# A change to a kernel

A Trainium2 kernel in Tile for eight cores. Each change is traced through the code before it is run; then its result is given, and at the end why.

## The inputs

From the reference program:

~~~python
D_MODEL = 1024
BATCH = 1
SEQ = 2048
DEPTH = 1
CHUNK = 64
N_MEM = 256
HEAD_DIM = 64
N_Q_HEADS = 8
N_KV_HEADS = 2
Q_PER_KV = N_Q_HEADS // N_KV_HEADS
WINDOW = 128
WINDOW_CHUNKS = WINDOW // CHUNK
ATTN_WIDTH = N_Q_HEADS * HEAD_DIM
KV_WIDTH = N_KV_HEADS * HEAD_DIM
POOL_WINDOWS = (2, 4, 8, 16)
POOL_GROUPS = len(POOL_WINDOWS)
POOL_WIDTH = D_MODEL // 2
POOL_GROUP_DIM = POOL_WIDTH // POOL_GROUPS
N_X_HEADS = 4
X_HEAD_DIM = D_MODEL // 8
X_WIDTH = N_X_HEADS * X_HEAD_DIM
N_BRANCHES = 3
IN_WIDTH = ATTN_WIDTH + 2 * KV_WIDTH + POOL_WIDTH + X_WIDTH
D_FF = 4 * D_MODEL
EPS = 1e-6
NEG_INF = -1e30
kernel_name = "gated_hybrid_window_pool_memory_block"
_drawn_inputs = setup_float32
def setup_float32(seed: int = 0) -> dict:
    key = jax.random.key(0)
    ks = jax.random.split(key, 20)
    f32 = jnp.float32
    def nrm(k, shape, fan_in):
        return jax.random.normal(k, shape, f32) * (fan_in ** -0.5)
    def gain(k, shape):
        return 1.0 + 0.02 * jax.random.normal(k, shape, f32)
    return {
        "x": jax.random.normal(ks[0], (BATCH, SEQ, D_MODEL), f32),
        "mem": jax.random.normal(ks[1], (BATCH, N_MEM, D_MODEL), f32),
        "norm_mix_g": gain(ks[2], (DEPTH, D_MODEL)),
        "norm_mem_g": gain(ks[3], (DEPTH, D_MODEL)),
        "w_in": nrm(ks[4], (DEPTH, D_MODEL, IN_WIDTH), D_MODEL),
        "attn_sinks": 0.5 * jax.random.normal(ks[5], (DEPTH, N_Q_HEADS), f32),
        "w_pool": nrm(ks[6], (DEPTH, POOL_GROUPS, POOL_GROUP_DIM, POOL_GROUP_DIM), POOL_GROUP_DIM),
        "pool_scale": gain(ks[7], (DEPTH, POOL_WIDTH)),
        "w_mem_kv": nrm(ks[8], (DEPTH, D_MODEL, 2 * X_WIDTH), D_MODEL),
        "w_branch_attn": nrm(ks[9], (DEPTH, ATTN_WIDTH, D_MODEL), ATTN_WIDTH),
        "w_branch_pool": nrm(ks[10], (DEPTH, POOL_WIDTH, D_MODEL), POOL_WIDTH),
        "w_branch_mem": nrm(ks[11], (DEPTH, X_WIDTH, D_MODEL), X_WIDTH),
        "w_gate": nrm(ks[12], (DEPTH, D_MODEL, N_BRANCHES * D_MODEL), D_MODEL),
        "b_gate": 0.02 * jax.random.normal(ks[13], (DEPTH, N_BRANCHES * D_MODEL), f32),
        "w_out": nrm(ks[14], (DEPTH, D_MODEL, D_MODEL), D_MODEL),
        "norm_mlp_g": gain(ks[15], (DEPTH, D_MODEL)),
        "w_up": nrm(ks[16], (DEPTH, D_MODEL, D_FF), D_MODEL),
        "w_down": nrm(ks[17], (DEPTH, D_FF, D_MODEL), D_FF),
        "norm_final_g": gain(ks[18], (D_MODEL,)),
    }
def setup_float32(seed=0):
    import zlib
    import numpy as np
    out = dict(_drawn_inputs(seed))
    spreads = {}
    factors = {'norm_mix_g': 5.168,
     'norm_mem_g': 8.0,
     'attn_sinks': 8.0,
     'pool_scale': 17.467,
     'b_gate': 8.0,
     'norm_mlp_g': 14.234,
     'norm_final_g': 8.449}
    for name, (base, spread) in spreads.items():
        noise = np.random.default_rng([zlib.crc32(name.encode()), seed]).standard_normal(out[name].shape)
        drawn = base * np.exp(spread * noise) if base else spread * noise
        out[name] = __import__('jax').numpy.asarray(drawn.astype(out[name].dtype))
    for name, factor in factors.items():
        out[name] = (out[name] * factor).astype(out[name].dtype)
    return out
def setup_inputs():
    return {k: jnp.asarray(v).astype(jnp.bfloat16) for k, v in setup_float32(0).items()}
~~~

## The kernel

This version passes the check below.

~~~python
import numpy as np
import concourse.bass as bass
import concourse.tile as tile
from concourse import mybir
F32 = mybir.dt.float32
BF = mybir.dt.bfloat16
AF = mybir.ActivationFunctionType
OP = mybir.AluOpType
AX = mybir.AxisListType
NCORE = 8
EPS = 1e-6
ALL = ("core_a", "core_b", "hbm")
def input_shard_spec():
    return {"w_mem_kv": (None, None, ALL)}
def _alibi_table():
    t = np.zeros((128, 2, 2, 128), np.float32)
    q = np.arange(64)[:, None]
    k = np.arange(128)[None, :]
    dist = np.abs(q + 64 - k).astype(np.float32)
    for g in range(2):
        for jp in range(2):
            for jj in range(2):
                head = g * 4 + jp * 2 + jj
                t[jj * 64:(jj + 1) * 64, g, jp, :] = -(2.0 ** -(head + 1)) * dist
    return t.reshape(128, 512)
def _core_table():
    t = np.zeros((NCORE, 128, 68), np.float32)
    for c in range(NCORE):
        t[c, :, 0] = 0.0 if c == 0 else 1.0
        t[c, :, 1] = -1e30 if c == 0 else 0.0
        t[c, :, 2] = -0.5
        for gi, w in enumerate((2, 4, 8, 16)):
            for j in range(16):
                cnt = min(w, c * 256 + j + 1)
                t[c, :, 4 + gi * 16 + j] = 1.0 / cnt
    return t
def kernel(tc, ins, outs):
    nc = tc.nc
    out = outs[0]
    x = ins["x"][0]
    mem = ins["mem"][0]
    pid = nc.sync.partition_id()
    alibi_d = nc.inline_tensor(_alibi_table(), name="alibi_tab")
    core_d = nc.inline_tensor(_core_table(), name="core_tab")
    ident_d = nc.inline_tensor(np.eye(128, dtype=np.float32), name="ident_tab")
    from contextlib import ExitStack
    with ExitStack() as es:
        cp = es.enter_context(tc.tile_pool(name="const", bufs=1))
        wp = es.enter_context(tc.tile_pool(name="w", bufs=8))
        ap_ = es.enter_context(tc.tile_pool(name="act", bufs=1))
        tp = es.enter_context(tc.tile_pool(name="tmp", bufs=3))
        ees = ExitStack()
        pp = es.enter_context(tc.tile_pool(name="ps", bufs=8, space=bass.MemoryType.PSUM))
        ep = ees.enter_context(tc.tile_pool(name="early", bufs=1))
        def psf():
            return pp.tile([128, 512], F32, name="ps", tag="ps")
        def psb():
            return pp.tile([128, 1024], BF, name="psb", tag="ps")
        xm = []
        core = cp.tile([128, 68], F32, name="core")
        for rb in range(2):
            t = ap_.tile([128, 1024], BF, name=f"xm{rb}")
            nc.sync.dma_start(out=t[:], in_=x[bass.ds(pid * 256 + rb * 128, 128), :])
            xm.append(t)
        xh = ep.tile([64, 1024], BF, name="xh")
        nc.sync.dma_start(out=xh[:], in_=x[bass.ds(((pid * 4 + 31) % 32) * 64, 64), :])
        nc.sync.dma_start(out=core[:], in_=core_d[bass.ds(pid, 1), :, :].rearrange("o p f -> (o p) f"))
        identf = cp.tile([128, 128], F32, name="identf")
        nc.scalar.dma_start(out=identf[:], in_=ident_d[:, :])
        vst = cp.tile([52, 128], BF, name="vst")
        for nm, r0, n in (("norm_mix_g", 0, 8), ("norm_mem_g", 8, 8), ("norm_mlp_g", 16, 8), ("b_gate", 24, 24), ("pool_scale", 48, 4)):
            nc.scalar.dma_start(out=vst[r0:r0 + n, :], in_=ins[nm].rearrange("o (k p) -> (o k) p", p=128))
        def wtile(src_ap, kk, cols):
            t = wp.tile([128, 8 * 512], BF, name="w", tag="w")
            v = t[:, :kk * cols].rearrange("p (k c) -> p k c", k=kk)
            nc.sync.dma_start(out=v, in_=src_ap.rearrange("(k p) c -> p k c", p=128))
            return v
        w_in = ins["w_in"][0]
        wkv = wtile(w_in[:, 512:768], 8, 256)
        wq = wtile(w_in[:, 0:512], 8, 512)
        memt = []
        for i in range(2):
            t = ep.tile([128, 1024], BF, name=f"mem{i}")
            nc.sync.dma_start(out=t[:], in_=mem[i * 128:(i + 1) * 128, :])
            memt.append(t)
        wmk = wtile(ins["w_mem_kv"][0], 8, 128)
        wu = wtile(w_in[:, 768:1280], 8, 512)
        wqx = wtile(w_in[:, 1280:1792], 8, 512)
        alibi = cp.tile([128, 512], F32, name="alibi")
        nc.scalar.dma_start(out=alibi[:], in_=alibi_d[:, :])
        sinkt = cp.tile([128, 4], BF, name="sinkt")
        sk = ins["attn_sinks"][0].rearrange("(a b) -> a b", b=2)
        for jj in range(2):
            src = sk[:, jj:jj + 1].rearrange("a b -> b a")
            nc.scalar.dma_start(out=sinkt[jj * 64:(jj + 1) * 64, :], in_=src.to_broadcast([64, 4]))
        wpool = cp.tile([128, 4, 128], BF, name="wpool")
        nc.scalar.dma_start(out=wpool[:], in_=ins["w_pool"][0].rearrange("g c d -> c g d"))
        gfin = cp.tile([128, 1024], BF, name="gfin")
        nc.scalar.dma_start(out=gfin[:], in_=ins["norm_final_g"].rearrange("(o d) -> o d", o=1).to_broadcast([128, 1024]))
        ident = cp.tile([128, 128], BF, name="ident")
        nc.vector.tensor_copy(ident[:], identf[:])
        vp = psb()
        nc.tensor.transpose(vp[:, :52], vst[:], ident[:52, :52])
        vec = cp.tile([128, 52], F32, name="vec")
        nc.vector.tensor_copy(vec[:], vp[:, :52])
        bgh = cp.tile([128, 24], F32, name="bgh")
        nc.vector.tensor_scalar(bgh[:], vec[:, 24:48], 0.5, None, OP.mult)
        g_mix, g_mem, g_mlp, pscale = vec[:, 0:8], vec[:, 8:16], vec[:, 16:24], vec[:, 48:52]
        mhalf = core[:, 2:3]
        def rstd_of(ss, rows, name, mask=None):
            v = tp.tile([128, 1], F32, name="rs_v", tag="rs_v")
            nc.vector.tensor_scalar(v[:rows, :], ss, 1.0 / 1024, EPS, OP.mult, OP.add)
            r = tp.tile([128, 1], F32, name="rs_r", tag="rs_r")
            nc.gpsimd.tensor_tensor(r[:rows, :], v[:rows, :], mhalf[:rows, :], OP.pow)
            if mask is not None:
                nc.vector.tensor_tensor(r[:rows, :], r[:rows, :], mask, OP.mult)
            return r
        def norm_T(src, rows, g, dst, mask=None):
            junk = tp.tile([128, 1024], BF, name="junk", tag="junk")
            ss = tp.tile([128, 1], F32, name="ss", tag="ss")
            nc.scalar.activation(junk[:rows, :], src, AF.Square, accum_out=ss[:rows, :])
            r = rstd_of(ss[:rows, :], rows, "r", mask)
            hn = tp.tile([128, 1024], BF, name="hn", tag="hn")
            nc.vector.tensor_scalar(hn[:rows, :], src, r[:rows, :], None, OP.mult)
            p = psb().rearrange("p (k r) -> p k r", k=8)
            for kt in range(8):
                nc.tensor.transpose(p[:, kt, :rows], hn[:rows, kt * 128:(kt + 1) * 128], ident[:rows, :rows])
            nc.vector.tensor_tensor(dst, p[:, :, :rows], g[:, :, None].to_broadcast([128, 8, rows]), OP.mult)
        hT = ap_.tile([128, 8, 320], BF, name="hT")
        norm_T(xm[0][:], 128, g_mix, hT[:, :, 64:192])
        norm_T(xm[1][:], 128, g_mix, hT[:, :, 192:320])
        norm_T(xh[:], 64, g_mix, hT[:, :, 0:64], mask=core[:64, 0:1])
        def mm8(ps, w, cols, rhs):
            for kt in range(8):
                nc.tensor.matmul(ps, w[:, kt, cols], rhs[:, kt, :], start=kt == 0, stop=kt == 7)
        kT = ep.tile([128, 320], BF, name="kT")
        vT = ep.tile([128, 320], BF, name="vT")
        for i, dst in enumerate((kT, vT)):
            p = psf()
            mm8(p[:, :320], wkv, slice(i * 128, (i + 1) * 128), hT)
            nc.scalar.copy(dst[:], p[:, :320])
        V = ep.tile([128, 4, 128], BF, name="V")
        p = psb()
        for n in range(4):
            nc.tensor.transpose(p[:, n * 128:(n + 1) * 128], vT[:, n * 64:n * 64 + 128], ident[:])
        nc.scalar.copy(V[:].rearrange("p n d -> p (n d)"), p[:, :512])
        hM = hT[:, :, 64:320]
        qT = ep.tile([128, 4, 4, 64], BF, name="qT")
        wqp = ep.tile([128, 4, 8, 128], BF, name="wqp")
        for g in range(2):
            for j in range(4):
                nc.any.tensor_copy(wqp[:, j, :, g * 64:(g + 1) * 64], wq[:, :, g * 256 + j * 64:g * 256 + (j + 1) * 64])
        for j in range(4):
            p = psf()
            for kt in range(8):
                nc.tensor.matmul(p[:, :256], wqp[:, j, kt, :], hM[:, kt, :], start=kt == 0, stop=kt == 7)
            nc.scalar.copy(qT[:, :, j, :], p[:, :256].rearrange("p (n q) -> p n q", n=4))
        memT = ep.tile([128, 8, 256], BF, name="memT")
        for i in range(2):
            norm_T(memt[i][:], 128, g_mem, memT[:, :, i * 128:(i + 1) * 128])
        mine = ep.tile([128, 256], BF, name="mine")
        p = psf()
        mm8(p[:, :256], wmk, slice(0, 128), memT)
        nc.vector.tensor_copy(mine[:], p[:, :256])
        mkv = ep.tile([128, 8, 256], BF, name="mkv")
        with tc.collective(replica_groups=[list(range(8))], shared_outs=[mkv[:]], sems=1) as cc:
            (recv,) = cc.sems
            cc.remote_dma_broadcast_einops(mkv[:], mine[:], remote_sem=recv, repeat="R p f -> S p R f")
            cc.wait_inc(recv, 16, acquire=[mkv[:]])
        uT = ep.tile([128, 4, 272], F32, name="uT")
        for gi in range(4):
            p = psf()
            mm8(p[:, :272], wu, slice(gi * 128, (gi + 1) * 128), hT[:, :, 48:320])
            nc.scalar.copy(uT[:, gi, :], p[:, :272])
        qxT = ep.tile([128, 4, 256], BF, name="qxT")
        for h in range(4):
            p = psf()
            mm8(p[:, :256], wqx, slice(h * 128, (h + 1) * 128), hM)
            nc.scalar.copy(qxT[:, h, :], p[:, :256])
        biasA = cp.tile([128, 2, 512], F32, name="biasA")
        al3 = alibi[:].rearrange("p (g f) -> p g f", g=2)
        for nn in range(2):
            nc.gpsimd.tensor_copy(biasA[:, :, nn * 256:(nn + 1) * 256], al3)
        bm = biasA[:].rearrange("p g (n j k) -> p g n j k", n=2, j=2)[:, :, 0, :, 0:64]
        for g in range(2):
            nc.vector.tensor_scalar(bm[:, g], bm[:, g], core[:, 1:2], None, OP.add)
        sinkb = cp.tile([128, 2, 2, 2], F32, name="sinkb")
        for nn in range(2):
            nc.vector.tensor_copy(sinkb[:, :, nn, :], sinkt[:].rearrange("p (g j) -> p g j", g=2))
        PT = ep.tile([128, 2, 4, 256], BF, name="PT")
        for npair in range(2):
            sps = [psf(), psf()]
            for nn in range(2):
                n = npair * 2 + nn
                for jp in range(2):
                    for g in range(2):
                        nc.tensor.matmul(
                            sps[g][:, (nn * 2 + jp) * 128:(nn * 2 + jp + 1) * 128],
                            qT[g * 64:(g + 1) * 64, n, 2 * jp:2 * jp + 2, :],
                            kT[g * 64:(g + 1) * 64, n * 64:n * 64 + 128], start=True, stop=True)
            for g in range(2):
                s = tp.tile([128, 512], F32, name="s", tag="s")
                if npair == 0:
                    in1 = biasA[:, g, :]
                    nc.vector.scalar_tensor_tensor(s[:], sps[g][:], 0.125, in1, OP.mult, OP.add)
                else:
                    in1 = al3[:, g, None, :].to_broadcast([128, 2, 256])
                    nc.vector.scalar_tensor_tensor(
                        s[:].rearrange("p (n f) -> p n f", n=2), sps[g][:].rearrange("p (n f) -> p n f", n=2),
                        0.125, in1, OP.mult, OP.add)
                s3 = s[:].rearrange("p (b k) -> p b k", b=4)
                mx = tp.tile([128, 4], F32, name="mx", tag="mx")
                nc.vector.tensor_reduce(mx[:], s3, AX.X, OP.max)
                skb = sinkb[:, g].rearrange("p n j -> p (n j)")
                nc.vector.tensor_tensor(mx[:], mx[:], skb, OP.max)
                nmx = tp.tile([128, 4], F32, name="nmx", tag="nmx")
                nc.vector.tensor_scalar(nmx[:], mx[:], -1.0, None, OP.mult)
                es_ = tp.tile([128, 4], F32, name="es_", tag="es_")
                nc.vector.tensor_tensor(es_[:], skb, mx[:], OP.subtract)
                nc.scalar.activation(es_[:], es_[:], AF.Exp)
                e = tp.tile([128, 512], F32, name="e", tag="e")
                sm = tp.tile([128, 4], F32, name="sm", tag="sm")
                for b in range(4):
                    nc.scalar.activation(e[:, b * 128:(b + 1) * 128], s3[:, b, :], AF.Exp, bias=nmx[:, b:b + 1], accum_out=sm[:, b:b + 1])
                nc.vector.tensor_tensor(sm[:], sm[:], es_[:], OP.add)
                nc.vector.reciprocal(sm[:], sm[:])
                pr = tp.tile([128, 512], BF, name="pr", tag="pr")
                nc.gpsimd.tensor_tensor(pr[:].rearrange("p (b k) -> p b k", b=4), e[:].rearrange("p (b k) -> p b k", b=4),
                                        sm[:, :, None].to_broadcast([128, 4, 128]), OP.mult)
                p = psb()
                for b in range(4):
                    nc.tensor.transpose(p[:, b * 128:(b + 1) * 128], pr[:, b * 128:(b + 1) * 128], ident[:])
                nc.vector.tensor_copy(PT[:, g, npair * 2:npair * 2 + 2, :].rearrange("p n f -> p (n f)"), p[:, :512])
        yaT = ep.tile([128, 4, 256], BF, name="yaT")
        for npair in range(2):
            p = psf()
            for nn in range(2):
                n = npair * 2 + nn
                for g in range(2):
                    nc.tensor.matmul(p[g * 64:(g + 1) * 64, nn * 256:(nn + 1) * 256], V[:, n, g * 64:(g + 1) * 64],
                                     PT[:, g, n, :], start=True, stop=True)
            for nn in range(2):
                n = npair * 2 + nn
                nc.vector.tensor_copy(yaT[:, :, n * 64:(n + 1) * 64], p[:, nn * 256:(nn + 1) * 256].rearrange("p (j q) -> p j q", j=4))
        ypT = ep.tile([128, 4, 256], BF, name="ypT")
        for gi in range(4):
            cur = uT[:, gi, :]
            w = 1
            for _ in range(gi + 1):
                nx = tp.tile([128, 272], F32, name="sw", tag="sw")
                lo = 2 * w - 1
                nc.gpsimd.tensor_tensor(nx[:, lo:], cur[:, lo:], cur[:, lo - w:272 - w], OP.add)
                cur = nx[:]
                w *= 2
            pl = tp.tile([128, 256], BF, name="pl", tag="pl")
            nc.vector.scalar_tensor_tensor(pl[:, 16:], cur[:, 32:272], 1.0 / w, uT[:, gi, 32:272], OP.mult, OP.subtract)
            fx = tp.tile([128, 16], F32, name="fx", tag="fx")
            nc.vector.tensor_tensor(fx[:], cur[:, 16:32], core[:, 4 + gi * 16:20 + gi * 16], OP.mult)
            nc.vector.tensor_tensor(pl[:, :16], fx[:], uT[:, gi, 16:32], OP.subtract)
            p = psf()
            nc.tensor.matmul(p[:, :256], wpool[:, gi, :], pl[:], start=True, stop=True)
            nc.scalar.activation(ypT[:, gi, :], p[:, :256], AF.Copy, scale=pscale[:, gi:gi + 1])
        mv = ep.tile([128, 2, 4, 128], BF, name="mv")
        for kb in range(2):
            p = psb()
            for h in range(4):
                nc.tensor.transpose(p[:, h * 128:(h + 1) * 128], mkv[:, 4 + h, kb * 128:(kb + 1) * 128], ident[:])
            nc.vector.tensor_copy(mv[:, kb].rearrange("p h d -> p (h d)"), p[:, :512])
        sc = 128.0 ** -0.5
        ymT = ep.tile([128, 4, 256], BF, name="ymT")
        for h in range(4):
            ps_ = psf()
            for qb in range(2):
                nc.tensor.matmul(ps_[:, qb * 256:(qb + 1) * 256], qxT[:, h, qb * 128:(qb + 1) * 128], mkv[:, h, :], start=True, stop=True)
            mx = tp.tile([128, 2], F32, name="mmx", tag="mmx")
            nc.vector.tensor_reduce(mx[:], ps_[:].rearrange("p (b k) -> p b k", b=2), AX.X, OP.max)
            nc.vector.tensor_scalar(mx[:], mx[:], -sc, None, OP.mult)
            e = tp.tile([128, 512], F32, name="e", tag="e")
            sm = tp.tile([128, 2], F32, name="msm", tag="msm")
            for qb in range(2):
                nc.scalar.activation(e[:, qb * 256:(qb + 1) * 256], ps_[:, qb * 256:(qb + 1) * 256], AF.Exp,
                                     bias=mx[:, qb:qb + 1], scale=sc, accum_out=sm[:, qb:qb + 1])
            nc.vector.reciprocal(sm[:], sm[:])
            pr = tp.tile([128, 512], BF, name="pr", tag="pr")
            for qb in range(2):
                nc.vector.tensor_scalar(pr[:, qb * 256:(qb + 1) * 256], e[:, qb * 256:(qb + 1) * 256], sm[:, qb:qb + 1], None, OP.mult)
            p = psb()
            p3 = p[:, :512].rearrange("p (k q) -> p k q", k=2)
            for kb in range(2):
                for qb in range(2):
                    nc.tensor.transpose(p3[:, kb, qb * 128:(qb + 1) * 128], pr[:, qb * 256 + kb * 128:qb * 256 + (kb + 1) * 128], ident[:])
            mpt = tp.tile([128, 512], BF, name="mpt", tag="mpt")
            nc.vector.tensor_copy(mpt[:], p[:, :512])
            p = psf()
            for kb in range(2):
                nc.tensor.matmul(p[:, :256], mv[:, kb, h, :], mpt[:, kb * 256:(kb + 1) * 256], start=kb == 0, stop=kb == 1)
            nc.scalar.copy(ymT[:, h, :], p[:, :256])
        w_gate = ins["w_gate"][0]
        wb_src = [ins["w_branch_attn"][0], ins["w_branch_pool"][0], ins["w_branch_mem"][0]]
        wg = {}
        for b in range(3):
            wg[b, 0] = wtile(w_gate[:, b * 1024:b * 1024 + 512], 8, 512)
        ta = wp.tile([128, 8 * 512], BF, name="w", tag="w")
        tav = ta[:].rearrange("p (k c) -> p k c", k=4)
        for g in range(2):
            nc.sync.dma_start(out=tav[g * 64:(g + 1) * 64], in_=wb_src[0][g * 256:(g + 1) * 256, :].rearrange("(j d) c -> d j c", d=64))
        wb = [tav, wtile(wb_src[1], 4, 1024), wtile(wb_src[2], 4, 1024)]
        for b in range(3):
            wg[b, 1] = wtile(w_gate[:, b * 1024 + 512:(b + 1) * 1024], 8, 512)
        ys = [yaT, ypT, ymT]
        mT = ap_.tile([128, 8, 256], BF, name="mT")
        for c in range(8):
            prods = []
            for b in range(3):
                p = psf()
                mm8(p[:, :256], wg[b, c // 4], slice((c % 4) * 128, (c % 4 + 1) * 128), hM)
                gt = tp.tile([128, 256], F32, name="gt", tag="gt", bufs=6)
                nc.scalar.activation(gt[:], p[:, :256], AF.Tanh, bias=bgh[:, b * 8 + c:b * 8 + c + 1], scale=0.5)
                p2 = psf()
                for kt in range(4):
                    nc.tensor.matmul(p2[:, :256], wb[b][:, kt, c * 128:(c + 1) * 128], ys[b][:, kt, :], start=kt == 0, stop=kt == 3)
                pd = tp.tile([128, 256], F32, name="pd", tag="pd", bufs=6)
                nc.vector.scalar_tensor_tensor(pd[:], gt[:], 1.0, p2[:, :256], OP.add, OP.mult)
                prods.append(pd)
            nc.gpsimd.tensor_tensor(prods[0][:], prods[0][:], prods[1][:], OP.add)
            nc.gpsimd.tensor_tensor(mT[:, c, :], prods[0][:], prods[2][:], OP.add)
        w_out = ins["w_out"][0]
        wo = [wtile(w_out[:, ch * 512:(ch + 1) * 512], 8, 512) for ch in range(2)]
        hmT = ap_.tile([128, 8, 256], BF, name="hmT")
        x2 = [ap_.tile([128, 1024], F32, name=f"x2_{rb}") for rb in range(2)]
        for rb in range(2):
            for ch in range(2):
                p = psf()
                for kt in range(8):
                    nc.tensor.matmul(p[:], mT[:, kt, rb * 128:(rb + 1) * 128], wo[ch][:, kt, :], start=kt == 0, stop=kt == 7)
                cs = slice(ch * 512, (ch + 1) * 512)
                nc.vector.scalar_tensor_tensor(x2[rb][:, cs], p[:], 0.5, xm[rb][:, cs], OP.mult, OP.add)
            norm_T(x2[rb][:], 128, g_mlp, hmT[:, :, rb * 128:(rb + 1) * 128])
        ees.close()
        lp = es.enter_context(tc.tile_pool(name="late", bufs=1, reuse_waits="tile"))
        w_up, w_down = ins["w_up"][0], ins["w_down"][0]
        upT = lp.tile([128, 32, 256], BF, name="upT")
        for fc in range(8):
            wu_ = wtile(w_up[:, fc * 512:(fc + 1) * 512], 8, 512)
            for fp in range(2):
                p = psf()
                for f in range(2):
                    mm8(p[:, f * 256:(f + 1) * 256], wu_, slice((fp * 2 + f) * 128, (fp * 2 + f + 1) * 128), hmT)
                r = tp.tile([128, 512], F32, name="r", tag="s")
                nc.vector.tensor_scalar(r[:], p[:], 0.0, None, OP.max)
                f0 = fc * 4 + fp * 2
                nc.scalar.activation(upT[:, f0:f0 + 2, :].rearrange("p f r -> p (f r)"), r[:], AF.Square)
        wd = [wtile(w_down[i * 512:(i + 1) * 512, :], 4, 1024) for i in range(8)]
        for rb in range(2):
            pd = [psf(), psf()]
            for f in range(32):
                for ch in range(2):
                    nc.tensor.matmul(pd[ch][:], upT[:, f, rb * 128:(rb + 1) * 128], wd[f // 4][:, f % 4, ch * 512:(ch + 1) * 512],
                                     start=f == 0, stop=f == 31)
            ss = tp.tile([128, 2], F32, name="ss2", tag="ss2")
            for ch in range(2):
                cs = slice(ch * 512, (ch + 1) * 512)
                nc.vector.tensor_tensor(x2[rb][:, cs], pd[ch][:], x2[rb][:, cs], OP.add)
                junk = tp.tile([128, 1024], BF, name="junk", tag="junk")
                nc.scalar.activation(junk[:, cs], x2[rb][:, cs], AF.Square, accum_out=ss[:, ch:ch + 1])
            nc.vector.tensor_tensor(ss[:, 0:1], ss[:, 0:1], ss[:, 1:2], OP.add)
            r = rstd_of(ss[:, 0:1], 128, "rf")
            o = ap_.tile([128, 1024], BF, name=f"o{rb}")
            nc.vector.scalar_tensor_tensor(o[:], x2[rb][:], r[:], gfin[:], OP.mult, OP.mult)
            every = lp.tile([128, 8, 1024], BF, name=f"every{rb}")
            with tc.collective(replica_groups=[list(range(8))], shared_outs=[every[:]], sems=1) as cc:
                (recv,) = cc.sems
                cc.remote_dma_broadcast_einops(every[:], o[:], remote_sem=recv, repeat="R p f -> S p R f")
                cc.wait_inc(recv, 16, acquire=[every[:]])
            nc.sync.dma_start(out=out[0].rearrange("(r b p) d -> b p r d", r=8, b=2)[rb], in_=every[:])
~~~

## The check

Each version is built for the chip and then run in the instruction-level simulator with its race detector on. The run must end, and the outputs must be finite and agree with the reference within bounds. A version can fail by a data race, a semaphore race, a deadlock, NaN or inf, wrong values, a read of memory that it has not written, or a refusal by the build. The simulator fills memory that was never written with NaN and refuses most reads of bytes that still belong to an earlier tile. Tile gives a tile its slot at its first write; tiles of one tag take their slots in the order in which the code first writes them, while other ready work may be reordered; a deadlock over slots is found when the kernel is built.

## Change 1, to the kernel above

~~~diff
--- before.py
+++ after.py
@@ -17,11 +17,11 @@
     q = np.arange(64)[:, None]
     k = np.arange(128)[None, :]
     dist = np.abs(q + 64 - k).astype(np.float32)
-    for g in range(2):
-        for jp in range(2):
-            for jj in range(2):
-                head = g * 4 + jp * 2 + jj
-                t[jj * 64:(jj + 1) * 64, g, jp, :] = -(2.0 ** -(head + 1)) * dist
+    for hp in range(2):
+        for g in range(2):
+            for tt in range(2):
+                head = g * 4 + tt * 2 + hp
+                t[tt * 64:(tt + 1) * 64, hp, g, :] = -(2.0 ** -(head + 1)) * dist
     return t.reshape(128, 512)
 def _core_table():
     t = np.zeros((NCORE, 128, 68), np.float32)
@@ -46,16 +46,16 @@
     from contextlib import ExitStack
     with ExitStack() as es:
         cp = es.enter_context(tc.tile_pool(name="const", bufs=1))
-        wp = es.enter_context(tc.tile_pool(name="w", bufs=8))
+        wp = es.enter_context(tc.tile_pool(name="w", bufs=10))
         ap_ = es.enter_context(tc.tile_pool(name="act", bufs=1))
-        tp = es.enter_context(tc.tile_pool(name="tmp", bufs=3))
+        tp = es.enter_context(tc.tile_pool(name="tmp", bufs=2))
         ees = ExitStack()
-        pp = es.enter_context(tc.tile_pool(name="ps", bufs=8, space=bass.MemoryType.PSUM))
+        pp = es.enter_context(tc.tile_pool(name="ps", bufs=2, space=bass.MemoryType.PSUM))
         ep = ees.enter_context(tc.tile_pool(name="early", bufs=1))
-        def psf():
-            return pp.tile([128, 512], F32, name="ps", tag="ps")
+        def psf(tag="mm"):
+            return pp.tile([128, 512], F32, name="ps_" + tag, tag=tag, bufs={"mm": 4, "at": 2, "tr": 2}[tag])
         def psb():
-            return pp.tile([128, 1024], BF, name="psb", tag="ps")
+            return pp.tile([128, 1024], BF, name="psb", tag="tr", bufs=2)
         xm = []
         core = cp.tile([128, 68], F32, name="core")
         for rb in range(2):
@@ -86,13 +86,22 @@
         wmk = wtile(ins["w_mem_kv"][0], 8, 128)
         wu = wtile(w_in[:, 768:1280], 8, 512)
         wqx = wtile(w_in[:, 1280:1792], 8, 512)
+        w_gate = ins["w_gate"][0]
+        wb_src = [ins["w_branch_attn"][0], ins["w_branch_pool"][0], ins["w_branch_mem"][0]]
+        wg = {}
+        for hf in range(2):
+            for b in range(3):
+                wg[b, hf] = wtile(w_gate[:, b * 1024 + hf * 512:b * 1024 + (hf + 1) * 512], 8, 512)
+        wb = [wtile(wb_src[b], 4, 1024) for b in range(3)]
+        w_out = ins["w_out"][0]
+        wo = [wtile(w_out[:, ch * 512:(ch + 1) * 512], 8, 512) for ch in range(2)]
         alibi = cp.tile([128, 512], F32, name="alibi")
         nc.scalar.dma_start(out=alibi[:], in_=alibi_d[:, :])
         sinkt = cp.tile([128, 4], BF, name="sinkt")
-        sk = ins["attn_sinks"][0].rearrange("(a b) -> a b", b=2)
-        for jj in range(2):
-            src = sk[:, jj:jj + 1].rearrange("a b -> b a")
-            nc.scalar.dma_start(out=sinkt[jj * 64:(jj + 1) * 64, :], in_=src.to_broadcast([64, 4]))
+        sk = ins["attn_sinks"].rearrange("o (g t p) -> o t p g", g=2, t=2)
+        for tt in range(2):
+            for hp in range(2):
+                nc.scalar.dma_start(out=sinkt[tt * 64:(tt + 1) * 64, hp * 2:hp * 2 + 2], in_=sk[:, tt, hp, :].to_broadcast([64, 2]))
         wpool = cp.tile([128, 4, 128], BF, name="wpool")
         nc.scalar.dma_start(out=wpool[:], in_=ins["w_pool"][0].rearrange("g c d -> c g d"))
         gfin = cp.tile([128, 1024], BF, name="gfin")
@@ -134,11 +143,15 @@
             for kt in range(8):
                 nc.tensor.matmul(ps, w[:, kt, cols], rhs[:, kt, :], start=kt == 0, stop=kt == 7)
         kT = ep.tile([128, 320], BF, name="kT")
+        kTs = ep.tile([128, 320], BF, name="kTs")
         vT = ep.tile([128, 320], BF, name="vT")
         for i, dst in enumerate((kT, vT)):
             p = psf()
             mm8(p[:, :320], wkv, slice(i * 128, (i + 1) * 128), hT)
             nc.scalar.copy(dst[:], p[:, :320])
+            if i == 0:
+                for g in range(2):
+                    nc.vector.tensor_copy(kTs[(1 - g) * 64:(2 - g) * 64, :], p[g * 64:(g + 1) * 64, :320])
         V = ep.tile([128, 4, 128], BF, name="V")
         p = psb()
         for n in range(4):
@@ -146,14 +159,9 @@
         nc.scalar.copy(V[:].rearrange("p n d -> p (n d)"), p[:, :512])
         hM = hT[:, :, 64:320]
         qT = ep.tile([128, 4, 4, 64], BF, name="qT")
-        wqp = ep.tile([128, 4, 8, 128], BF, name="wqp")
-        for g in range(2):
-            for j in range(4):
-                nc.any.tensor_copy(wqp[:, j, :, g * 64:(g + 1) * 64], wq[:, :, g * 256 + j * 64:g * 256 + (j + 1) * 64])
         for j in range(4):
             p = psf()
-            for kt in range(8):
-                nc.tensor.matmul(p[:, :256], wqp[:, j, kt, :], hM[:, kt, :], start=kt == 0, stop=kt == 7)
+            mm8(p[:, :256], wq, slice(j * 128, (j + 1) * 128), hM)
             nc.scalar.copy(qT[:, :, j, :], p[:, :256].rearrange("p (n q) -> p n q", n=4))
         memT = ep.tile([128, 8, 256], BF, name="memT")
         for i in range(2):
@@ -187,17 +195,17 @@
         sinkb = cp.tile([128, 2, 2, 2], F32, name="sinkb")
         for nn in range(2):
             nc.vector.tensor_copy(sinkb[:, :, nn, :], sinkt[:].rearrange("p (g j) -> p g j", g=2))
-        PT = ep.tile([128, 2, 4, 256], BF, name="PT")
+        PT = ep.tile([128, 2, 4, 2, 128], BF, name="PT")
         for npair in range(2):
-            sps = [psf(), psf()]
+            sps = [psf("at"), psf("at")]
             for nn in range(2):
                 n = npair * 2 + nn
-                for jp in range(2):
-                    for g in range(2):
+                for g in range(2):
+                    for hp in range(2):
                         nc.tensor.matmul(
-                            sps[g][:, (nn * 2 + jp) * 128:(nn * 2 + jp + 1) * 128],
-                            qT[g * 64:(g + 1) * 64, n, 2 * jp:2 * jp + 2, :],
-                            kT[g * 64:(g + 1) * 64, n * 64:n * 64 + 128], start=True, stop=True)
+                            sps[hp][:, (nn * 2 + g) * 128:(nn * 2 + g + 1) * 128],
+                            qT[hp * 64:(hp + 1) * 64, n, 2 * g:2 * g + 2, :],
+                            (kT if hp == g else kTs)[hp * 64:(hp + 1) * 64, n * 64:n * 64 + 128], start=True, stop=True)
             for g in range(2):
                 s = tp.tile([128, 512], F32, name="s", tag="s")
                 if npair == 0:
@@ -230,15 +238,16 @@
                 p = psb()
                 for b in range(4):
                     nc.tensor.transpose(p[:, b * 128:(b + 1) * 128], pr[:, b * 128:(b + 1) * 128], ident[:])
-                nc.vector.tensor_copy(PT[:, g, npair * 2:npair * 2 + 2, :].rearrange("p n f -> p (n f)"), p[:, :512])
+                nc.vector.tensor_copy(PT[:, g, npair * 2:npair * 2 + 2].rearrange("p n g f -> p (n g f)"), p[:, :512])
         yaT = ep.tile([128, 4, 256], BF, name="yaT")
         for npair in range(2):
             p = psf()
             for nn in range(2):
                 n = npair * 2 + nn
                 for g in range(2):
-                    nc.tensor.matmul(p[g * 64:(g + 1) * 64, nn * 256:(nn + 1) * 256], V[:, n, g * 64:(g + 1) * 64],
-                                     PT[:, g, n, :], start=True, stop=True)
+                    for hp in range(2):
+                        nc.tensor.matmul(p[hp * 64:(hp + 1) * 64, (nn * 2 + g) * 128:(nn * 2 + g + 1) * 128], V[:, n, g * 64:(g + 1) * 64],
+                                         PT[:, hp, n, g, :], start=True, stop=True)
             for nn in range(2):
                 n = npair * 2 + nn
                 nc.vector.tensor_copy(yaT[:, :, n * 64:(n + 1) * 64], p[:, nn * 256:(nn + 1) * 256].rearrange("p (j q) -> p j q", j=4))
@@ -269,7 +278,7 @@
         sc = 128.0 ** -0.5
         ymT = ep.tile([128, 4, 256], BF, name="ymT")
         for h in range(4):
-            ps_ = psf()
+            ps_ = psf("at")
             for qb in range(2):
                 nc.tensor.matmul(ps_[:, qb * 256:(qb + 1) * 256], qxT[:, h, qb * 128:(qb + 1) * 128], mkv[:, h, :], start=True, stop=True)
             mx = tp.tile([128, 2], F32, name="mmx", tag="mmx")
@@ -295,37 +304,34 @@
             for kb in range(2):
                 nc.tensor.matmul(p[:, :256], mv[:, kb, h, :], mpt[:, kb * 256:(kb + 1) * 256], start=kb == 0, stop=kb == 1)
             nc.scalar.copy(ymT[:, h, :], p[:, :256])
-        w_gate = ins["w_gate"][0]
-        wb_src = [ins["w_branch_attn"][0], ins["w_branch_pool"][0], ins["w_branch_mem"][0]]
-        wg = {}
-        for b in range(3):
-            wg[b, 0] = wtile(w_gate[:, b * 1024:b * 1024 + 512], 8, 512)
-        ta = wp.tile([128, 8 * 512], BF, name="w", tag="w")
-        tav = ta[:].rearrange("p (k c) -> p k c", k=4)
-        for g in range(2):
-            nc.sync.dma_start(out=tav[g * 64:(g + 1) * 64], in_=wb_src[0][g * 256:(g + 1) * 256, :].rearrange("(j d) c -> d j c", d=64))
-        wb = [tav, wtile(wb_src[1], 4, 1024), wtile(wb_src[2], 4, 1024)]
-        for b in range(3):
-            wg[b, 1] = wtile(w_gate[:, b * 1024 + 512:(b + 1) * 1024], 8, 512)
         ys = [yaT, ypT, ymT]
         mT = ap_.tile([128, 8, 256], BF, name="mT")
-        for c in range(8):
+        gT = ep.tile([128, 24, 256], BF, name="gT")
+        for hf in range(2):
+            for b in range(3):
+                for cp2 in range(2):
+                    p = psf()
+                    for i in range(2):
+                        cc_ = cp2 * 2 + i
+                        mm8(p[:, i * 256:(i + 1) * 256], wg[b, hf], slice(cc_ * 128, (cc_ + 1) * 128), hM)
+                    gi0 = b * 8 + hf * 4 + cp2 * 2
+                    gt = tp.tile([128, 512], F32, name="gt", tag="s")
+                    for i in range(2):
+                        gi = gi0 + i
+                        nc.scalar.activation(gt[:, i * 256:(i + 1) * 256], p[:, i * 256:(i + 1) * 256], AF.Tanh, bias=bgh[:, gi:gi + 1], scale=0.5)
+                    nc.gpsimd.tensor_scalar(gT[:, gi0:gi0 + 2, :].rearrange("p c r -> p (c r)"), gt[:], 1.0, None, OP.add)
+        for c in range(0, 8, 2):
             prods = []
             for b in range(3):
-                p = psf()
-                mm8(p[:, :256], wg[b, c // 4], slice((c % 4) * 128, (c % 4 + 1) * 128), hM)
-                gt = tp.tile([128, 256], F32, name="gt", tag="gt", bufs=6)
-                nc.scalar.activation(gt[:], p[:, :256], AF.Tanh, bias=bgh[:, b * 8 + c:b * 8 + c + 1], scale=0.5)
                 p2 = psf()
-                for kt in range(4):
-                    nc.tensor.matmul(p2[:, :256], wb[b][:, kt, c * 128:(c + 1) * 128], ys[b][:, kt, :], start=kt == 0, stop=kt == 3)
-                pd = tp.tile([128, 256], F32, name="pd", tag="pd", bufs=6)
-                nc.vector.scalar_tensor_tensor(pd[:], gt[:], 1.0, p2[:, :256], OP.add, OP.mult)
+                for i in range(2):
+                    for kt in range(4):
+                        nc.tensor.matmul(p2[:, i * 256:(i + 1) * 256], wb[b][:, kt, (c + i) * 128:(c + i + 1) * 128], ys[b][:, kt, :], start=kt == 0, stop=kt == 3)
+                pd = tp.tile([128, 512], F32, name="pd", tag="pd", bufs=4)
+                nc.vector.tensor_tensor(pd[:], gT[:, b * 8 + c:b * 8 + c + 2, :].rearrange("p c r -> p (c r)"), p2[:], OP.mult)
                 prods.append(pd)
             nc.gpsimd.tensor_tensor(prods[0][:], prods[0][:], prods[1][:], OP.add)
-            nc.gpsimd.tensor_tensor(mT[:, c, :], prods[0][:], prods[2][:], OP.add)
-        w_out = ins["w_out"][0]
-        wo = [wtile(w_out[:, ch * 512:(ch + 1) * 512], 8, 512) for ch in range(2)]
+            nc.gpsimd.tensor_tensor(mT[:, c:c + 2, :].rearrange("p c r -> p (c r)"), prods[0][:], prods[2][:], OP.add)
         hmT = ap_.tile([128, 8, 256], BF, name="hmT")
         x2 = [ap_.tile([128, 1024], F32, name=f"x2_{rb}") for rb in range(2)]
         for rb in range(2):
@@ -352,7 +358,7 @@
                 nc.scalar.activation(upT[:, f0:f0 + 2, :].rearrange("p f r -> p (f r)"), r[:], AF.Square)
         wd = [wtile(w_down[i * 512:(i + 1) * 512, :], 4, 1024) for i in range(8)]
         for rb in range(2):
-            pd = [psf(), psf()]
+            pd = [psf("at" if rb else "mm") for _ in range(2)]
             for f in range(32):
                 for ch in range(2):
                     nc.tensor.matmul(pd[ch][:], upT[:, f, rb * 128:(rb + 1) * 128], wd[f // 4][:, f % 4, ch * 512:(ch + 1) * 512],
@@ -367,7 +373,7 @@
             r = rstd_of(ss[:, 0:1], 128, "rf")
             o = ap_.tile([128, 1024], BF, name=f"o{rb}")
             nc.vector.scalar_tensor_tensor(o[:], x2[rb][:], r[:], gfin[:], OP.mult, OP.mult)
-            every = lp.tile([128, 8, 1024], BF, name=f"every{rb}")
+            every = lp.tile([128, 8, 1024], BF, name="every")
             with tc.collective(replica_groups=[list(range(8))], shared_outs=[every[:]], sems=1) as cc:
                 (recv,) = cc.sems
                 cc.remote_dma_broadcast_einops(every[:], o[:], remote_sem=recv, repeat="R p f -> S p R f")
~~~

### Trace

1. The hunks, in order.
- `_alibi_table`: index order becomes (tt rows, hp, g).
- Pools: `w` 8 to 10 slots, `tmp` 3 to 2, PSUM tag `ps` split into `mm` 4, `at` 2, `tr` 2.
- `wg`, `wb`, `wo` loads move to the front; the split load `tav` becomes a plain `wtile`.
- `sinkt`: four DMAs through a new view `sk`.
- `kTs`, a half-swapped copy of `kT`, is added.
- `wqp` is dropped; `qT` comes from `wq` directly.
- `PT` becomes [128, 2, 4, 2, 128]; score and value matmuls are re-indexed by hp and g.
- `ps_` moves to tag `at`.
- Gates go through a new `gT`, two column blocks at a time; branch products are two blocks wide.
- Final `pd` uses `mm` for rb 0 and `at` for rb 1; `every` gets one name, so one slot.

2. Head numbering. `mm8(p[:, :256], wq, slice(j * 128, ...), hM)` puts head 2j+hp on partitions hp*64 onward of `qT[:, :, j, :]`. Scores take `2 * g:2 * g + 2`, so j = 2g+tt and the head is 4g+2tt+hp. That is the table's `head = g * 4 + tt * 2 + hp`, stored at rows tt*64, slots hp, g. For hp=1, g=0, tt=1, both sides give head 3. The KV group is head//4 = g, as under the old numbering g*4+j.

3. Does the key operand match? `kT` has group g on partitions g*64. `kTs[(1 - g) * 64:(2 - g) * 64, :]` receives `p[g * 64:(g + 1) * 64, :320]`, so both halves are written. With hp=0, g=1, `kTs[0:64]` holds group 1. With hp=1, g=0, `kTs[64:128]` holds group 0. With hp=g, `kT` serves. Both operands start at hp*64, so the row tile agrees.

4. Is the `kTs` copy legal? VectorE reads one PSUM input and writes bf16 to SBUF. Input and output start in different quadrants; the Trainium skill's VectorE page tracks the start quadrant of reads and of writes separately and treats a change as a hold. Its hang needs two SBUF inputs, absent here. ScalarE's `nc.scalar.copy(dst[:], p[:, :320])` reads the same bank, and the skill's PSUM page counts read against read as a collision. Both are accesses to one tile, and Tile serializes a same-bank pair of two engines within a tensor. Closed.

5. Score banks. `sps[hp]` is written only from row tile hp, into columns (nn*2+g)*128. The two row tiles, which can overlap, use two different banks. All four column blocks are single matmuls with `start=True, stop=True`, so a bit clear harms no running sum.

6. Softmax. Its loop variable g now means hp. `biasA[:, g, :]` and `al3[:, g]` have hp as second index and (nn, g) blocks inside. `bm` masks the first 64 keys of n=0 for both inner values, as needed. Sinks: `"o (g t p) -> o t p g"` gives sk[0, tt, hp, g] = head 4g+2tt+hp, at rows tt*64, columns hp*2+g. `sinkb[:, hp, nn, g]` flattens to block nn*2+g, the score block. The DMA source is [1, 2] broadcast to [64, 2]; four DMAs cover all of `sinkt`.

7. Values. Four transposes give [key, (nn, g, tt, q)]; `PT[:, g, npair*2:npair*2+2]` is 2*2*128 = 512 contiguous elements. `PT[:, hp, n, g, :]` is [128, 128]; `V[:, n, g*64:...]` is the right group. Output lands on partitions hp*64, columns (nn*2+g)*128 + tt*64 + q. The `(j q)` view then has j = 2g+tt, head 2j+hp. `wtile(wb_src[0], 4, 1024)` puts row kt*128 + hp*64 + d at partition hp*64+d, which is the same head. The order agrees end to end.

8. Gates. hf=1, b=2, cp2=1, i=1: `cc_` = 3, weight column 2048+512+384 = 2944 = 23*128; `gi` = 16+4+2+1 = 23. First trip: 0 and 0. `gT[:, b * 8 + c:b * 8 + c + 2, :]` reads exactly that index. Every `gT` block is written by `nc.gpsimd.tensor_scalar`, all-SBUF operands, before any product. In `p` and `p2` the group i=0 ends before i=1 clears the bank's bits, so no sum is lost. The VectorE product has one PSUM input. Rounding 1+tanh to bf16 costs about 2^-9 relative, in line with other bf16 intermediates.

9. Can the ten `w` slots deadlock? Order: 1 wkv, 2 wq, 3 wmk, 4 wu, 5 wqx, 6–11 wg, 12–14 wb, 15–16 wo, 17–24 up, 25–32 down. Tile 11 waits for wkv, 15 for wqx, 16 for wg[0,0], 17 for wg[1,0], 22 for wb[0], 25 for wo[0], 32 for up tile 22. Each reader of tile i-10 needs nothing from tile i. Gates sit behind memory attention in tag `mm`, hence behind the collective. Could the collective wait behind the load of tile 16? It has no data or slot dependence on that tile, and ready work may be reordered around a load without a slot. No cycle.

10. PSUM and tmp rings. 4+2+2 = 8 banks; both tile shapes are 2 KiB. `sps` holds two `at`; the next pair follows its readers. Final `pd` holds two of four `mm`, then two `at`. In `tmp`, the `sw` chain needs old and new only: two slots. `pd` has four slots with three live; the adds that free them need no later `pd`. Closed.

11. SBUF bytes per partition: const about 10,880; w 81,920; act 29,696; tmp about 12,224*2 + 8,192 = 32,640; early 50,816, including `gT` 12,288 and `kTs` 640. Total about 205,952 against about 212,800. Late needs 16,384*2 = 32,768 and lies inside early's space. It fits.

12. One `every` slot: can a peer's rb 1 broadcast land while the rb 0 output DMA still reads? `shared_outs=[every[:]]` declares the write, so the new tile's first write needs the release of the old one, whose last accessor is `nc.sync.dma_start(out=..., in_=every[:])`. A peer waits for the collective's ready signal, which follows that slot. The output DMA waits only on collective 0, so there is no cycle either. The internals of that handshake are not printed; this remains the least certain point.

13. Forecast. Index maps, banks, slots and space all close. The riskiest new access is the remote write into the reused `every`, closed by `shared_outs=[every[:]]` and the ready signals. Next is the shifted `kTs` copy, closed in step 4. A pass is expected.

Verdict before the run: it passes the check (chance of passing: 83 in 100).

### Result

The version passed the check.

## Why change 1 passed

A near version deadlocked:

~~~text
concourse.bass_interp.DeadlockException: Deadlock detected!
Tile w_154 (needed by I-155, InstDMACopy from kernel.py::76) is waiting for a slot of tag 'w' (without tag= or offset=, a tile's tag is its name) of pool 'w' (bufs=9); all of that tag's slots are held by w_132, w_138, w_140, w_142, w_144, w_146, w_148, w_150, w_152.
If the tiles on a line above must be live at the same time, raise bufs= for their tag or give some of them another tag.
Core 0, ins I-157, InstDMACopy from kernel.py::98 deadlocked waiting for instruction I-155, InstDMACopy from kernel.py::76 to start in instruction I-157
[cut]
~~~

From that version to this one (the hunks that bear on the fault; 10 others are left out):

~~~diff
--- before.py
+++ after.py
@@ -47,5 +47,5 @@
     with ExitStack() as es:
         cp = es.enter_context(tc.tile_pool(name="const", bufs=1))
-        wp = es.enter_context(tc.tile_pool(name="w", bufs=9))
+        wp = es.enter_context(tc.tile_pool(name="w", bufs=10))
         ap_ = es.enter_context(tc.tile_pool(name="act", bufs=1))
         tp = es.enter_context(tc.tile_pool(name="tmp", bufs=2))
@@ -93,9 +93,5 @@
             for b in range(3):
                 wg[b, hf] = wtile(w_gate[:, b * 1024 + hf * 512:b * 1024 + (hf + 1) * 512], 8, 512)
-        ta = wp.tile([128, 8 * 512], BF, name="w", tag="w")
-        tav = ta[:].rearrange("p (k c) -> p k c", k=4)
-        for g in range(2):
-            nc.sync.dma_start(out=tav[g * 64:(g + 1) * 64], in_=wb_src[0][g * 256:(g + 1) * 256, :].rearrange("(j d) c -> d j c", d=64))
-        wb = [tav, wtile(wb_src[1], 4, 1024), wtile(wb_src[2], 4, 1024)]
+        wb = [wtile(wb_src[b], 4, 1024) for b in range(3)]
         w_out = ins["w_out"][0]
         wo = [wtile(w_out[:, ch * 512:(ch + 1) * 512], 8, 512) for ch in range(2)]
@@ -160,12 +160,7 @@
         hM = hT[:, :, 64:320]
         qT = ep.tile([128, 4, 4, 64], BF, name="qT")
-        wqp = wp.tile([128, 4, 8, 128], BF, name="w", tag="w")
-        for g in range(2):
-            for j in range(4):
-                nc.any.tensor_copy(wqp[:, j, :, g * 64:(g + 1) * 64], wq[:, :, g * 256 + j * 64:g * 256 + (j + 1) * 64])
         for j in range(4):
             p = psf()
-            for kt in range(8):
-                nc.tensor.matmul(p[:, :256], wqp[:, j, kt, :], hM[:, kt, :], start=kt == 0, stop=kt == 7)
+            mm8(p[:, :256], wq, slice(j * 128, (j + 1) * 128), hM)
             nc.scalar.copy(qT[:, :, j, :], p[:, :256].rearrange("p (n q) -> p n q", n=4))
         memT = ep.tile([128, 8, 256], BF, name="memT")
~~~

The easiest place to break is the `w` ring. Tile's rule, stated in the check, is that tiles of one tag get slots at first write, in code order. In the passing version all loads through `wo` stand before the attention in code order, and nothing early depends on a `w` tile written later: `mm8(p[:, :256], wq, slice(j * 128, (j + 1) * 128), hM)` reads `wq` directly.

The near version had `wqp = wp.tile([128, 4, 8, 128], BF, name="w", tag="w")`, filled by copies from `wq`, after five input weights, six gates, three branches and two `wo`: the seventeenth tile. Counting names back from w_154, the nine holders are likely `wq` (w_132), `wmk`, `wu`, `wqx` and five gate tiles; w_154 is the sixth gate tile, and I-157 the `tav` load behind it. `wq` is freed only by the `wqp` copies, which queue behind w_154. `wmk`, `wu` and `wqx` stay held likely because their `psf()` tiles follow the `qT` ones in tag `mm`, and those need `wqp`. That is the cycle.

Removing `wqp` breaks it. Ten slots with `wqp` kept would by the same count stop at the next tile (not run). The original kernel kept `wqp` in the early pool, outside this tag.

The trace in hindsight. The forecast was right. Step 9 decided it: sixteen front tiles, ten slots, and no reader of tile i-10 needing tile i or a later one, which holds because `wqp` takes no slot of the tag. It did not say that its count depends on this. In the printed base `wqp` was in the early pool, so this change never had it in the ring; only the near version did. Steps 2, 3, 6 and 7 settle the head order, and the byte sum of step 11 recounts to about 205,952. Step 12 rested on the collective handshake, which is not printed; the simulator run settles for this build that the reused `every` slot raised no race, and that the `kTs` copy in step 4 was accepted. Neither settles the chip.

To carry over. When weight loads are moved ahead of their use in one tag, list every tile of that tag in first-write order, including scratch tiles filled by compute, and check that no tile's release waits on the tile that needs its slot, `bufs` places later in that list, or on one behind it.
